# A change to a kernel

A Trainium2 kernel in raw Bass. Each change is traced through the code before it is run; then its result is given, and at the end why.

## The inputs

From the reference program:

~~~python
D_MODEL = 1024
BATCH = 1
SEQ = 256
DEPTH = 2
N_MEM = 256
CONV_WIDTH = D_MODEL
CONV_KERNEL = 31
DIFF_HEADS = 8
DIFF_HEAD_DIM = D_MODEL // DIFF_HEADS // 2
ATTN_WIDTH = DIFF_HEADS * 2 * DIFF_HEAD_DIM
IN_COLS = 2 * CONV_WIDTH + 3 * ATTN_WIDTH + 2 * D_MODEL
Q_BLOCK = 128
ROPE_THETA = 10000.0
X_HEADS = 4
X_HEAD_DIM = D_MODEL // X_HEADS
N_GROUPS = 4
EXPERTS_PER_GROUP = 8
N_EXPERTS = N_GROUPS * EXPERTS_PER_GROUP
TOP_K = 2
EXPERT_FF = D_MODEL // 2
MOE_BLOCK = 128
RMS_EPS = 1e-6
LN_EPS = 1e-5
kernel_name = 'hybrid_conformer_diffattn_hmoe_encoder'
_drawn_inputs = setup_inputs
def setup_inputs(seed: int = 0) -> dict:
    key = jax.random.key(seed)
    ks = iter(jax.random.split(key, 40))
    def w(shape, fan_in):
        return jax.random.normal(next(ks), shape, jnp.float32) * (fan_in ** -0.5)
    def gain(shape):
        return 1.0 + 0.02 * jax.random.normal(next(ks), shape, jnp.float32)
    def small(shape, s):
        return s * jax.random.normal(next(ks), shape, jnp.float32)
    L, D = DEPTH, D_MODEL
    return {
        'x': jax.random.normal(next(ks), (BATCH, SEQ, D), jnp.float32),
        'mem': jax.random.normal(next(ks), (BATCH, N_MEM, D), jnp.float32),
        'positions': jnp.broadcast_to(jnp.arange(SEQ, dtype=jnp.int32), (BATCH, SEQ)),
        'norm_mix_g': gain((L, D)),
        'w_in': w((L, D, IN_COLS), D),
        'conv_dw': w((L, CONV_KERNEL, CONV_WIDTH), CONV_KERNEL),
        'conv_db': small((L, CONV_WIDTH), 0.02),
        'conv_ln_g': gain((L, CONV_WIDTH)),
        'conv_ln_b': small((L, CONV_WIDTH), 0.02),
        'w_conv_out': w((L, CONV_WIDTH, D), CONV_WIDTH),
        'lam_q1': small((L, DIFF_HEAD_DIM), 0.1),
        'lam_k1': small((L, DIFF_HEAD_DIM), 0.1),
        'lam_q2': small((L, DIFF_HEAD_DIM), 0.1),
        'lam_k2': small((L, DIFF_HEAD_DIM), 0.1),
        'subln_g': gain((L, 2 * DIFF_HEAD_DIM)),
        'w_attn_out': w((L, ATTN_WIDTH, D), ATTN_WIDTH),
        'w_out': w((L, D, D), D),
        'norm_mem_g': gain((L, D)),
        'norm_x_g': gain((L, D)),
        'w_xq': w((L, D, D), D),
        'w_xkv': w((L, D, 2 * D), D),
        'w_xo': w((L, D, D), D),
        'norm_ffn_g': gain((L, D)),
        'w_group': w((L, D, N_GROUPS), D),
        'b_group': small((L, N_GROUPS), 0.01),
        'w_router': w((L, D, N_EXPERTS), D),
        'b_router': small((L, N_EXPERTS), 0.01),
        'w1': w((L, N_EXPERTS, D, EXPERT_FF), D),
        'w3': w((L, N_EXPERTS, D, EXPERT_FF), D),
        'w2': w((L, N_EXPERTS, EXPERT_FF, D), EXPERT_FF),
        'final_norm_g': gain((D,)),
    }
def setup_inputs(seed=0):
    import zlib
    import numpy as np
    out = dict(_drawn_inputs(seed))
    spreads = {}
    factors = {'norm_x_g': 5.616, 'b_group': 3.303, 'final_norm_g': 2.925}
    for name, (base, spread) in spreads.items():
        noise = np.random.default_rng([zlib.crc32(name.encode()), seed]).standard_normal(out[name].shape)
        drawn = base * np.exp(spread * noise) if base else spread * noise
        out[name] = __import__('jax').numpy.asarray(drawn.astype(out[name].dtype))
    for name, factor in factors.items():
        out[name] = (out[name] * factor).astype(out[name].dtype)
    return out
~~~

## The kernel

This version passes the check below. Parts that the changes do not touch are left out, as marked.

~~~python
import math
from contextlib import ExitStack
import numpy as np
import concourse.bass as bass
from concourse import mybir
P = 128
F32 = mybir.dt.float32
F32R = mybir.dt.float32r
I32 = mybir.dt.int32
ALU = mybir.AluOpType
ACT = mybir.ActivationFunctionType
AX = mybir.AxisListType
LAYERS = 2
T = 256
TT = T // P
D = 1024
DC = D // P
KERN = 31
PAD = KERN // 2
# ... lines 20 to 27 left out
SLAB = 512
RING = 6
PAIRS = EXPERTS // 2
# ... lines 31 to 38 stand in the diff
K_SUB = K_RB + NR
# ... lines 40 to 44 left out
C_MEAN = C_TRI + P
# ... lines 46 to 49 left out
C_MLO = C_INVF + 1
# ... lines 51 to 57 stand in the diff
MAGIC = 12582912.0
# ... lines 59 to 65 stand in the diff
LATE_STEPS = 2 * (4 - EARLY) + 2
LAND = 2
# ... lines 68 to 101 stand in the diff
    return WHERE[job][0]
def turn(job):
    return WHERE[job][1]
# ... lines 105 to 109 left out
class Chain:
    def __init__(self, eng, sem):
        self.eng, self.sem, self.n = eng, sem, 0
    def note(self, ins):
        ins.then_inc(self.sem, 1)
        self.n += 1
        return self.n
    def after(self, n):
        self.eng.wait_ge(self.sem, n)
    def link(self, ins):
        self.after(self.note(ins))
def constants():
# ... lines 122 to 124 left out
    for b in range(0, P, 2 * HALF):
        for d in range(HALF):
            c[b + HALF + d, C_ROT + b + d] = -1.0
# ... lines 128 to 133 stand in the diff
    step = np.float32(-math.log(10000.0))
    c[:, C_INVF] = np.exp(step * (p % HALF).astype(np.float32) / np.float32(HALF))
# ... lines 136 to 141 left out
def encoder(nc, consts, x, mem, positions, norm_mix_g, w_in, conv_dw, conv_db, conv_ln_g, conv_ln_b, w_conv_out,
# ... lines 143 to 145 left out
    with ExitStack() as ctx:
        def sb(name, shape, dt=F32):
            return ctx.enter_context(nc.sbuf_tensor(name, shape, dt))
        def sem(name):
            return ctx.enter_context(nc.semaphore(name))
        ring = sb("ring", [P, RING, DC * SLAB])
# ... lines 152 to 158 stand in the diff
        cst = sb("cst", [P, NCON])
        pk = sb("pk", [P, LAYERS, NPK])
        cur = sb("cur", [P, NPK])
# ... lines 162 to 168 stand in the diff
        operand_bytes = DC * T * 4
        wsplit = nc.alloc_sbuf_tensor_at("weight_split", [P, SPLITS, 2, DC * P], F32R,
                                         offset=ring_at + LAND * DC * SLAB * 4).ap()
# ... lines 172 to 176 left out
        u_s = o_s = m_s = x_s = (xsplit[:, 0], xsplit[:, 1])
        mem_s = xo_s = (xsplit[:, 2], xsplit[:, 3])
        conv_s = (conv_hi, conv_lo)
        def chunks(i):
# ... lines 181 to 188 stand in the diff
        kT = chunks(2)
        merged = chunks(2)
        v = rows(3)
        xv = rows(3)
# ... lines 193 to 201 left out
        mean_m = cst[:, C_MEAN:C_MEAN + P]
        iota = cst[:, C_IOTA:C_IOTA + CAP]
        par = cur[:, 0:K_WR].rearrange("p (c r) -> p c r", c=DC)
# ... lines 205 to 216 left out
        sg = wk(0, 2, 2, T)
# ... lines 218 to 220 left out
        E = wk(0, 2, 2, T)
# ... lines 222 to 228 left out
        ss = small[:, 82:84]
        xnm = small[:, 84:92].rearrange("p (s c) -> p s c", s=XHEADS)
        xsm = small[:, 92:100].rearrange("p (s c) -> p s c", s=XHEADS)
# ... lines 232 to 237 stand in the diff
        def rt(*shape):
            n = int(np.prod(shape))
# ... lines 240 to 288 left out
        cst_in, x_in, par_in, pos_in, mem_in, lam_in, sub_in, router_in = (sem(n) for n in (
            "consts_in", "x_in", "params_in", "pos_in", "mem_in", "lambdas_in", "subln_in", "router_params_in"))
        st_rows, st_mss, st_mvar, st_msq, st_mn, st_mt, st_mg, st_msto = (sem("setup_" + n) for n in (
            "rows_turned", "mem_squares", "mem_variance", "mem_root", "mem_normed", "mem_turned",
            "mem_scaled", "mem_stored"))
        st_ang, st_cs, st_dot, st_exp, st_ch = (sem("setup_" + n) for n in (
            "angles", "sincos", "lambda_dots", "lambda_exps", "vector_chain"))
        mt_in, mem_ready = sem("mem_t_in"), sem("layer_mem_ready")
        layer_end, layer_go = sem("layer_end"), sem("layer_go")
        first_slot_seen = sem("first_slot_seen")
        np_ready, np_seen = sem("passes_ready"), sem("passes_seen")
        layer_clear = sem("layer_clear")
        sel_ready, spread_ready, xg_done, gt_done, xe_ready, scat_ready, up_half, up_done, up_out, upt_done, silu_ready, \
            upt_ready, y_done, y_out, added = (sem("moe_" + n) for n in (
                "select_ready", "spread_ready", "gathered", "spread_turned", "tokens_ready", "scatter_ready",
                "up_first_half", "up_done", "up_out", "up_turned", "silu_ready", "hidden_ready", "down_done", "down_out", "added"))
# ... lines 305 to 312 stand in the diff
        w_hi, w_lo, w_used = sem("weights_high"), sem("weights_low"), sem("weights_used")
        hi_ready, lo_ready, mem_hi, mem_lo, conv_hi_ready, conv_lo_ready, m_hi, xo_hi = (sem(n) for n in (
            "operand_high_ready", "operand_low_ready", "memory_high", "memory_low", "conv_high_ready",
            "conv_low_ready", "merged_high", "cross_high"))
        n_ss, n_var, n_root, n_inv, n_ready, n_turned = (sem("norm_" + n) for n in (
# ... lines 318 to 325 stand in the diff
            "scores", "max_ready", "exp_ready", "mix_ready", "mix_turned", "mix_columns", "values", "rows_out"))
        gate_raw, gate_ready, o_var, o_root, o_norm = (sem(n) for n in (
            "gates_raw", "gates_ready", "subln_variance", "subln_root", "subln_ready"))
        xk_ready, xv_ready, merged_ready, h_ready, xq_ready = (sem(n) for n in (
            "xk_ready", "xv_ready", "merged_ready", "h_ready", "xq_ready"))
        xs_full, xnm_ready, xexp_ready, xp_ready, xt_full, xt_ready, xo_ready = (sem("cross_" + n) for n in (
# ... lines 332 to 335 left out
        cleared = range(first_sem.num, last_sem.num + 1)
        block = ctx.enter_context(nc.Block())
        def slab_source(name, L):
            kind, half = name[:-1], int(name[-1])
            c = {"a": 0, "g": D, "q": 2 * D, "k": 3 * D, "v": 4 * D, "gc": 5 * D, "ga": 6 * D}
            if kind in c:
                w, c0 = w_in, c[kind]
            elif kind in ("xk", "xv"):
                w, c0 = w_xkv, D * (kind == "xv")
            else:
                w, c0 = {"co": w_conv_out, "ao": w_attn_out, "wo": w_out, "xq": w_xq, "xo": w_xo}[kind], 0
# ... lines 347 to 351 left out
            return slot(PAIR_SLOTS[j])
# ... lines 353 to 359 stand in the diff
            return w[:, 2 * c:2 * c + 2, :] if by_rows(SLABS[n]) else w[:, :, c * P:(c + 1) * P]
# ... lines 361 to 364 left out
        def _(sp):
# ... lines 366 to 372 stand in the diff
                return w[L, e, k * D // 2:(k + 1) * D // 2, :].rearrange("(c p) n -> p c n", p=P)
            def experts(L, i, skip=0, waited=False):
                n = sp.snap(m)
                ups = [(w1, 2 * i), (w3, 2 * i), (w1, 2 * i + 1), (w3, 2 * i + 1)]
                def left(early, step):
                    steps = EARLY_STEPS if early else LATE_STEPS
                    sp.wait_ge(freed[0 if early else 1], (n + L) * steps + (steps + step + 1))
# ... lines 380 to 425 left out
        def _(pool):
# ... lines 427 to 434 left out
            for i in range(LAYERS):
                src = memT[:].rearrange("p c t -> p (c t)") if i == 0 else big[:, 1 + i, :]
# ... lines 437 to 442 stand in the diff
                                       ALU.subtract).then_inc(w_lo, 1)
                    if k == SPLITS - 1:
                        pool.wait_ge(mem_lo, 4)
                        pool.wait_ge(st_msto, 16 * LAYERS)
                        pool.dma_start(memT[:], mem_t_dram[L].rearrange("p (c t) -> p c t", c=DC)).then_inc(mt_in, 16)
                    if k % QUARTERS == QUARTERS - 1:
                        pool.wait_ge(w_lo, k + 1)
                        pool.sem_inc(split_out, 1)
# ... lines 451 to 459 left out
                pool.sem_inc(mem_ready, 1)
                pool.sem_inc(layer_end, 1)
                pool.wait_ge(layer_go, L + 1)
# ... lines 463 to 466 left out
        def _(act):
# ... lines 468 to 479 stand in the diff
                                  lv[i].partition_broadcast(P)).then_inc(lam_in, 16)
            for i in range(LAYERS):
# ... lines 482 to 502 left out
            with act.Fori(0, LAYERS) as L:
# ... lines 504 to 514 left out
                def ahead(job):
                    split_to(LAST_QUARTER[job] + SPLITS)
# ... lines 517 to 547 left out
                def out(job, dst, ready, n, func=ACT.Copy, scale=1.0):
                    if job in LAST_QUARTER:
                        ahead(job)
                    evac(job, dst, func, scale).then_inc(ready, 1)
                    act.wait_ge(ready, n)
                    act.sem_inc(free[bank(job)], 1)
                split_to(1)
                act.wait_ge(mem_ready, L + 1)
                for j in range(4):
                    act.activation(mem_s[0][:, 2 * j:2 * j + 2, :], memT[:, 2 * j:2 * j + 2, :],
                                   ACT.Copy).then_inc(mem_hi, 1)
# ... lines 559 to 562 left out
                for j in range(2):
                    out(f"xk.{j}", xkT[:, 2 * j:2 * j + 2, :], xk_ready, j + 1)
# ... lines 565 to 573 stand in the diff
                    else:
                        act.wait_ge(glu_ready, 4)
# ... lines 576 to 581 stand in the diff
                for s in range(ATTN_STEPS + 1):
                    if s < ATTN_STEPS:
# ... lines 584 to 587 left out
                        for c in range(2):
                            ins = act.activation(E[:, s % 2, c, :], ps[:, score_banks(s) + c, 0:T], ACT.Exp,
                                                 bias=nmx[:, s, c:c + 1], accum_out=sm[:, s, c:c + 1])
# ... lines 591 to 594 left out
                    if s >= 5 and s % 4 == 1 or s == ATTN_STEPS:
# ... lines 596 to 600 left out
                        act.activation(o_all[:, 4 * g:4 * g + 4, :].rearrange("p s e -> p (s e)"), ps[:, VALUE_BANK, :],
                                       ACT.Copy).then_inc(o_ready, 1)
                split_to(QUARTERS * SLABS.index("xk1") + 4)
                act.wait_ge(o_var, 1)
                act.activation(ssq, ssq, ACT.Sqrt).then_inc(o_root, 1)
                out("xk.2", xkT[:, 4:6, :], xk_ready, 3)
                for j in range(4):
# ... lines 608 to 628 stand in the diff
                scale_rows(1, [1])
                for j in range(2):
                    out(f"xv.{j}", xv[:, j % 2, 0:SLAB], xv_ready, j + 1)
# ... lines 632 to 634 left out
                def xexp(hd):
                    act.wait_ge(xnm_ready, hd + 1)
                    for s in range(TT):
                        act.activation(E[:, hd % 2, s, :], ps[:, 4 + hd % 2, s * T:(s + 1) * T], ACT.Exp,
                                       bias=xnm[:, hd, s:s + 1], accum_out=xsm[:, hd, s:s + 1]).then_inc(xexp_ready, 1)
# ... lines 640 to 697 left out
                act.wait_ge(layer_go, L + 1)
# ... lines 699 to 702 left out
            act.activation(ss, ss, ACT.Sqrt).then_inc(fin_sq, 1)
# ... lines 704 to 710 stand in the diff
# ... lines 711 to 761 left out
            with dve.Fori(0, LAYERS) as L:
                ch = Chain(dve, dch)
                def both(job):
                    return ps[:, bank(job), :].rearrange("p (c t) -> p c t", c=2)
# ... lines 766 to 790 left out
                def turned_low(kind, dst, row, n):
                    for c in range(DC):
                        low(f"{kind}{c // 2}", dst, c, 1, (hi_ready, n + 2 * (c // 2) + 2), par[:, c, row:row + 1], lo_ready)
                        if c % 2:
                            dve.wait_ge(lo_ready, n + c + 1)
                            dve.sem_inc(free[bank(f"{kind}{c // 2}")], 1)
                for j in range(4):
                    dve.wait_ge(mem_hi, j + 1)
                    dve.tensor_tensor(mem_s[1][:, 2 * j:2 * j + 2, :], memT[:, 2 * j:2 * j + 2, :],
                                      mem_s[0][:, 2 * j:2 * j + 2, :].bitcast(F32), ALU.subtract).then_inc(mem_lo, 1)
                dve.tensor_copy(cur[:, 0:K_WR], pk[:, L, 0:K_WR]).then_inc(cur_ready, 1)
# ... lines 802 to 833 stand in the diff
                dve.wait_ge(st_msto, 16 * LAYERS)
                cos2 = rope_cs[:, 0:1, :].to_broadcast([P, 2, T])
                sin2 = rope_cs[:, 1:2, :].to_broadcast([P, 2, T])
                for j in range(8):
# ... lines 838 to 851 stand in the diff
                                      negate=True).then_inc(nm_ready, 1)
                dve.wait_ge(rope_ready, 8)
                row_max(0)
                for s in range(ATTN_STEPS):
# ... lines 856 to 866 left out
                    dve.scalar_tensor_tensor(amix[:, s % 2, :], E[:, s % 2, 0, :], rc[:, 0:1], etmp, ALU.mult,
                                             ALU.add).then_inc(a_ready, 1)
                    if s % 2 == 1:
                        job = f"gate.{s // 2}"
                        g, j = ((gate_c, s // 2) if s < 8 else (gate_a, s // 2 - 4))
                        dve.wait_ge(full[bank(job)], turn(job))
# ... lines 873 to 880 stand in the diff
                ch.link(dve.tensor_reduce(ssq, sqo, AX.X, ALU.add))
                dve.tensor_scalar(ssq, ssq, 1.0 / P, LN_EPS, ALU.mult, ALU.add).then_inc(o_var, 1)
                dve.wait_ge(o_root, 1)
# ... lines 884 to 906 stand in the diff
                mg = {}
                for j in range(4):
                    job = f"ao.{j}"
                    dve.wait_ge(full[bank(job)], turn(job))
# ... lines 911 to 913 left out
                    dve.sem_inc(free[bank(job)], 1)
# ... lines 915 to 1070 left out
        def _(pe):
            prow = big[:, 0, :].rearrange("p (l d) -> p l d", l=LAYERS)
# ... lines 1073 to 1079 stand in the diff
                                        ident[0:ROWS, 0:ROWS])
            last.then_inc(st_rows, 1)
            def turn_rows(dst, src, j):
                for c in range(2):
                    for s in range(TT):
                        last = pe.transpose(dst[:, c * T + s * P:c * T + (s + 1) * P],
                                            src[:, s, (2 * j + c) * P:(2 * j + c + 1) * P], ident)
                return last
# ... lines 1088 to 1094 left out
            with pe.Fori(0, LAYERS) as L:
                def begin(job):
                    if turn(job) > 1:
                        pe.wait_ge(free[bank(job)], turn(job) - 1)
                    return ps[:, bank(job), :]
# ... lines 1100 to 1124 left out
                def col_jobs(kind, slab, jobs, xs, after=None, have=None):
                    q = QUARTERS * SLABS.index(slab)
                    for n, j in enumerate(jobs):
                        job = f"{kind}{j}"
                        dst = begin(job)
                        for c in range(2):
                            columns(dst[:, c * T:(c + 1) * T], q + 2 * n + c, xs, job if c else None,
                                    have if n == c == 0 else None)
                        if after:
                            after(j)
                def row_jobs(kind, slab, jobs, xs, after=None, have=None):
                    q0 = QUARTERS * SLABS.index(slab)
                    dst = [begin(f"{kind}{j}") for j in jobs]
                    for c in range(QUARTERS):
                        q = q0 + c
# ... lines 1140 to 1146 stand in the diff
                                pe.matmul(dst[s], xh, hi[:, k, :], start=(c == 0 and k == 0), stop=False)
                                pe.matmul(dst[s], xl, hi[:, k, :], start=False, stop=False)
                        settle()
                        pe.wait_ge(w_lo, q + 1)
                        for s in range(TT):
                            for k in range(2):
                                last = pe.matmul(dst[s], xs[0][:, 2 * c + k, s * P:(s + 1) * P], lo[:, k, :],
                                                 start=False, stop=(c == QUARTERS - 1 and k == 1))
                            if c == QUARTERS - 1 and s < TT - 1:
                                last.then_inc(full[bank(f"{kind}{jobs[s]}")], 1)
                        used(last, f"{kind}{jobs[-1]}" if c == QUARTERS - 1 else None)
                        if after and c == 0:
                            after()
                def turn_norm(kind, src):
                    for j in range(4):
                        job = f"{kind}{j}"
                        turn_rows(begin(job), src, j).then_inc(full[bank(job)], 1)
                col_jobs("xk.", "xk0", (0, 1), mem_s, have=(mem_lo, 0, 2))
                settle()
# ... lines 1166 to 1185 stand in the diff
# ... lines 1186 to 1226 left out
                def xk_job(j):
                    dst = begin(f"xk.{j}")
                    for c in range(2):
                        columns(dst[:, c * T:(c + 1) * T], QUARTERS * SLABS.index("xk1") + 2 * (j - 2) + c, mem_s,
# ... lines 1231 to 1243 stand in the diff
                    for c in range(2):
                        for s in range(TT):
                            last = pe.transpose(dst[:, c * T + s * P:c * T + (s + 1) * P],
# ... lines 1247 to 1261 stand in the diff
                pe.wait_ge(n_ready, 2)
# ... lines 1263 to 1307 left out
                for hd in range(2, XHEADS + 2):
                    if hd < XHEADS:
                        xscores(hd)
# ... lines 1311 to 1317 stand in the diff
                pe.wait_ge(h_ready, 8)
# ... lines 1319 to 1424 left out
~~~

## The check

Each version is built for the chip and then run in the instruction-level simulator with its race detector on. The run must end, and the outputs must be finite and agree with the reference within bounds. A version can fail by a data race, a semaphore race, a deadlock, NaN or inf, wrong values, a read of memory that it has not written, or a refusal by the build. The simulator fills memory that was never written with NaN and refuses most reads of bytes that still belong to an earlier tile. The race detector takes semaphore waits and drains, with what follows from them, as order. Queue order serves between TensorE's matmuls and transposes, except in the row-tile case below; on another engine it does not order a compute instruction's write after an earlier compute instruction's read, whatever the distance. It also counts as data races, when nothing orders them, two engines on one PSUM bank and 32-partition quadrant, reads included; two matmuls from different row tiles of one tiling mode into one bank and quadrant; and two Pool instructions in which different Q7 cores both read or both write the same 16 partitions, the cores being counted from each operand's start partition. A wait on an engine's compute instruction covers its earlier compute instructions. Most reads of SBUF or PSUM bytes last written under another tensor's name are refused, padding included.

## Change 1, to the kernel above

~~~diff
--- before.py
+++ after.py
@@ -31,8 +31,8 @@
 CAP = 32
 MAX_PASSES = T // CAP
 HALVES = D // SLAB
-R_DB, R_LNG, R_LNB, R_MIX, R_MEM, R_X, R_FFN = range(KERN, KERN + 7)
-ROWS = KERN + 7
+R_LNG, R_LNB, R_MIX, R_MEM, R_X, R_FFN = range(6)
+ROWS = 6
 NR = GROUPS + EXPERTS
 K_WR = DC * ROWS
 K_RB = K_WR + DC * NR
@@ -51,7 +51,13 @@
 C_MHI = C_MLO + 1
 C_LAM = C_MHI + 1
 C_OML = C_LAM + LAYERS
-NCON = C_OML + LAYERS
+TURNS = 80
+PERIOD = 2 * TURNS
+PROD = 3 * TURNS // 2
+C_FWD = C_OML + LAYERS
+C_INV = C_FWD + 3 * 2 * PROD
+C_TAPS = C_INV + 2 * P
+NCON = C_TAPS + 2 * PROD
 RMS_EPS = 1e-6
 LN_EPS = 1e-5
 TWO_PI = (6.28125, 0.0019350051879882812, 3.019916e-07)
@@ -59,7 +65,6 @@
 SIN_MAX = 3.1415925
 SLABS = ["xk0", "a0", "g0", "a1", "g1", "q0", "q1", "k0", "k1", "v0", "v1", "gc0", "gc1", "ga0", "ga1",
          "xk1", "ao0", "ao1", "co0", "co1", "wo0", "wo1", "xv0", "xv1", "xq0", "xq1", "xo0", "xo1"]
-TAPS = ((7, 22, 5, 2), (3, 2, 14), 2)
 PAIR_SLOTS = [4, 0, 1, 2, 3, 5]
 EARLY = 3
 EARLY_STEPS = 2 * EARLY
@@ -68,34 +73,39 @@
 QUARTERS = 4
 SPLITS = 4
 NQ = QUARTERS * len(SLABS)
-TURN = 4
+BANKS = 8
 def pairs(name):
     return [f"{name}{j}" for j in range(4)]
 ATTN_STEPS = HEADS * TT
-JOBS = (["xk.0", "xk.1"] + pairs("nm") + ["a.0", "a.1", "g.0", "g.1", "a.2", "a.3", "g.2", "g.3"] + pairs("q.") + pairs("k.")
-        + pairs("v."))
+EARLY_JOBS = (["xk.0", "xk.1"] + pairs("nm") + pairs("wf") + ["a.0", "a.1", "g.0", "g.1", "a.2", "a.3", "g.2", "g.3"]
+              + pairs("f.0") + ["q.0"] + pairs("f.1") + ["q.1", "q.2", "y.0", "y.1", "q.3", "y.2", "y.3", "k.0", "k.1", "k.2"]
+              + pairs("ct") + ["k.3"] + pairs("v."))
+JOBS = list(EARLY_JOBS)
 for _j in range(ATTN_STEPS // 2):
     JOBS += [f"gate.{_j}"]
-JOBS += ["xk.2", "mean"] + pairs("oT") + ["xk.3", "var"] + pairs("ao.") + pairs("co.") + pairs("wo.")
+JOBS += ["xk.2"] + pairs("oT") + ["xk.3"] + pairs("ao.") + pairs("co.") + pairs("wo.")
 JOBS += ["xv.0", "xv.1"] + pairs("nx") + ["xv.2", "xv.3"] + pairs("xq.") + pairs("px") + pairs("xo.") + pairs("nf")
 JOBS += ["router", "rank"]
 def banks_of_jobs():
-    where, used, last = {}, [0] * TURN, -1
-    for job in JOBS:
-        n = TURN // 2 if job.startswith("gate") else TURN
-        last = (last + 1) % n
-        used[last] += 1
-        where[job] = (last, used[last])
+    where, used, at = {}, [0] * BANKS, [-1] * BANKS
+    for n, job in enumerate(JOBS):
+        banks = (0, 1, 2, 3, 4, 6, 7) if job in EARLY_JOBS else (0, 1) if job.startswith("gate") else (0, 1, 2, 3)
+        b = min(banks, key=lambda x: at[x])
+        at[b] = n
+        used[b] += 1
+        where[job] = (b, used[b])
     return where
 WHERE = banks_of_jobs()
 def last_quarters():
     at = {}
-    for kind in ("a", "g", "q", "k", "xk", "ao", "co", "xq"):
+    for kind in ("q", "k", "xk", "ao", "co", "xq"):
         for j in range(4):
             at[f"{kind}.{j}"] = QUARTERS * SLABS.index(f"{kind}{j // 2}") + (1, 3)[j % 2]
-    for kind in ("v", "xv", "wo", "xo"):
+    for kind in ("a", "g", "v", "xv", "wo", "xo"):
         for j in range(4):
             at[f"{kind}.{j}"] = QUARTERS * SLABS.index(f"{kind}{j // 2}") + 3
+    for j in range(4):
+        at[f"wf{j}"] = at["xk.1"]
     return at
 LAST_QUARTER = last_quarters()
 def bank(job):
@@ -128,6 +138,24 @@
             c[b + d, C_ROT + b + HALF + d] = 1.0
     c[:, C_TRI:C_TRI + P] = (p[:, None] < p[None, :]) / D
     c[:, C_MEAN:C_MEAN + P] = 1.0 / D
+    angle = np.pi * (2 * np.arange(TURNS) + 1) / PERIOD
+    zero = np.zeros_like(angle)
+    def forward(n):
+        return np.concatenate([np.cos(angle * n) + np.sin(angle * n), np.cos(angle * n), np.sin(angle * n)])
+    span = P + KERN - 1
+    for m, shift in enumerate((PAD, PAD + P, PAD - P)):
+        for t in range(P):
+            if 0 <= t + shift < span:
+                c[t, C_FWD + m * 2 * PROD:C_FWD + (m + 1) * 2 * PROD] = forward(t + shift)
+    for t in range(P):
+        cos, sin = np.cos(angle * t) * 2 / PERIOD, np.sin(angle * t) * 2 / PERIOD
+        back = np.concatenate([cos + sin, sin, -cos])
+        c[0:PROD, C_INV + t] = back[0:PROD]
+        c[0:PROD, C_INV + P + t] = back[PROD:]
+        c[PROD, C_INV + t] = 1.0
+    for k in range(KERN):
+        re, im = np.cos(angle * k), -np.sin(angle * k)
+        c[k, C_TAPS:C_TAPS + 2 * PROD] = np.concatenate([re, im - re, re + im])
     c[:, C_IOTA:C_IOTA + CAP] = np.arange(CAP)
     c[:, C_THR:C_THR + MAX_PASSES - 1] = CAP * np.arange(1, MAX_PASSES)
     c[:, C_DESC:C_DESC + EXPERTS] = EXPERTS - np.arange(EXPERTS)
@@ -152,7 +180,6 @@
         ring_at = nc.sbuf_base - RING * DC * SLAB * 4
         h = sb("h", [P, TT, D])
         uT = sb("uT", [P, DC, T])
-        glu_pad = sb("glu_pad", [P, DC, T + 2 * PAD + 2])
         big = sb("big", [P, 7, DC * T])
         big_at = nc.sbuf_base - 7 * DC * T * 4
         memT = sb("memT", [P, DC, T])
@@ -162,7 +189,6 @@
         rope_cs = sb("rope_cs", [P, 2, T])
         work = sb("work", [P, 2304])
         small = sb("small", [P, 224])
-        rs_ln = sb("rs_ln", [P, T])
         npass_i = sb("npass_i", [P, 1], I32)
         ps = ctx.enter_context(nc.psum_tensor("ps", [P, 8, SLAB], F32))
         quarter_bytes = 2 * DC * P * 4
@@ -181,8 +207,14 @@
             return big[:, i, :].rearrange("p (c t) -> p c t", c=DC)
         def rows(i):
             return big[:, i, :].rearrange("p (s d) -> p s d", s=TT)
-        glu = glu_pad[:, :, PAD:PAD + T]
-        sq = chunks(1)
+        glu = rows(5)
+        y_conv = rows(5)
+        prods = (rows(4), rows(0))
+        taps_in = big[0:KERN, 4, 0:D]
+        taps_f = rows(6)
+        fwd = [[cst[:, C_FWD + m * 2 * PROD:C_FWD + (m + 1) * 2 * PROD] for m in ms] for ms in ((0, 1), (2, 0))]
+        inv = (cst[0:PROD + 1, C_INV:C_INV + P], cst[0:PROD, C_INV + P:C_INV + 2 * P])
+        taps_m = cst[0:KERN, C_TAPS:C_TAPS + 2 * PROD]
         xkT = uT
         conv = chunks(0)
         qT = chunks(1)
@@ -232,6 +264,9 @@
         cnt1 = small[:, 100:101]
         thr7 = small[:, 101:108]
         mss = small[:, 112:114]
+        ln_stats = small[:, 120:144].rearrange("p (s h w) -> p s h w", s=TT, h=HALVES)
+        ln_mv = small[:, 144:148].rearrange("p (s w) -> p s w", s=TT)
+        ln_rs = small[:, 148:150]
         ahead_buf = [[big[:, b, :].rearrange("p (c n) -> p c n", c=DC // 2) for b in half] for half in ((0, 5), (1, 2))]
         rbuf = work
         roff = [0]
@@ -305,8 +340,8 @@
         fin_g, fin_ss, fin_var, fin_sq, fin_ch, fin_out, out_done = (sem("final_" + n) for n in (
             "gain_in", "squares", "variance", "root", "chain", "rows_ready", "stored"))
         first_sem = sem("bank_full_0")
-        full = [first_sem] + [sem(f"bank_full_{b}") for b in range(1, TURN)]
-        free = [sem(f"bank_free_{b}") for b in range(TURN)]
+        full = [first_sem] + [sem(f"bank_full_{b}") for b in range(1, BANKS)]
+        free = [sem(f"bank_free_{b}") for b in range(BANKS)]
         dch, ach = sem("vector_chain"), sem("scalar_chain")
         cur_ready = sem("layer_params_ready")
         ups_used = sem("layer_up_halves_used")
@@ -318,8 +353,9 @@
             "squares", "variance", "root", "root_inverse", "first_rows_ready", "columns_ready"))
         n_ready_act = sem("norm_other_rows_ready")
         sig_ready, glu_ready = sem("glu_sigmoid_ready"), sem("glu_ready")
-        conv_ready, ln_xc, ln_sq, ln_var, ln_root, ln_y, ln_out = (sem(n) for n in (
-            "conv_ready", "ln_centred", "ln_squared", "ln_variance", "ln_root", "ln_scaled", "ln_silu_ready"))
+        taps_landed, taps_ready, conv_y, ln_var, ln_root, ln_y, ln_out = (sem(n) for n in (
+            "conv_taps_landed", "conv_taps_transformed", "conv_rows_ready", "ln_variance", "ln_root", "ln_scaled",
+            "ln_silu_ready"))
         qraw_ready, rope_full, rope_ready = sem("rope_raw_ready"), sem("rope_turned"), sem("rope_ready")
         v_ready = sem("v_ready")
         s_full, nm_ready, exp_ready, a_ready, at_full, at_ready, pv_full, o_ready = (sem("attn_" + n) for n in (
@@ -353,7 +389,7 @@
         def down_slot(j):
             return ring[:, PAIR_SLOTS[j], :].rearrange("p (c n) -> p c n", c=FC)
         def by_rows(name):
-            return name[:-1] in ("v", "xv", "wo", "xo")
+            return name[:-1] in ("a", "g", "v", "xv", "wo", "xo")
         def landed_quarter(q):
             n, c = q // QUARTERS, q % QUARTERS
             w = slot(n % LAND)
@@ -366,7 +402,7 @@
             sp.dma_start(memN, mem[0].rearrange("(s p) d -> p s d", p=P)).then_inc(mem_in, 16)
             sp.dma_start(h[:], x[0].rearrange("(s p) d -> p s d", p=P)).then_inc(x_in, 16)
             sp.wait_ge(cst_in, 16)
-            sp.wait_ge(par_in, 16 * 8)
+            sp.wait_ge(par_in, 16 * 6)
             m = sp.alloc_register("sp_unit")
             sp.reg_mov(m, 0)
             def up_half_source(w, L, e, k):
@@ -437,6 +473,10 @@
                 pool.dma_start(mem_t_dram[(i - 1) % LAYERS], src).then_inc(st_msto, 16)
             pool.sem_inc(mem_ready, 1)
             with pool.Fori(0, LAYERS) as L:
+                pool.dma_start(taps_in, conv_dw[L]).then_inc(taps_landed, 16)
+                for b in range(TT):
+                    pool.dma_start(prods[0][PROD:PROD + 1, b, :],
+                                   conv_db[L].rearrange("(o d) -> o d", o=1)).then_inc(taps_landed, 16)
                 for k in range(NQ):
                     pool.wait_ge(w_hi, k + 1)
                     pool.tensor_tensor(split_quarter(k, 1), landed_quarter(k), split_quarter(k, 0).bitcast(F32),
@@ -468,12 +508,9 @@
             act.dma_start(work[:, 0:T].bitcast(I32), positions[0].partition_broadcast(P)).then_inc(pos_in, 16)
             act.dma_start(cst[:], consts).then_inc(cst_in, 16)
             prow = big[:, 0, :].rearrange("p (l d) -> p l d", l=LAYERS)
-            for s, r0, r1 in ((conv_dw.rearrange("l k d -> k l d"), 0, KERN), (conv_db, R_DB, R_DB + 1),
-                              (conv_ln_g, R_LNG, R_LNG + 1), (conv_ln_b, R_LNB, R_LNB + 1),
-                              (norm_mix_g, R_MIX, R_MIX + 1), (norm_mem_g, R_MEM, R_MEM + 1),
-                              (norm_x_g, R_X, R_X + 1), (norm_ffn_g, R_FFN, R_FFN + 1)):
-                s = s if r1 - r0 > 1 else s.rearrange("(o l) d -> o l d", o=1)
-                act.dma_start(prow[r0:r1], s).then_inc(par_in, 16)
+            for row, s in ((R_LNG, conv_ln_g), (R_LNB, conv_ln_b), (R_MIX, norm_mix_g), (R_MEM, norm_mem_g),
+                           (R_X, norm_x_g), (R_FFN, norm_ffn_g)):
+                act.dma_start(prow[row:row + 1], s.rearrange("(o l) d -> o l d", o=1)).then_inc(par_in, 16)
             for j, lv in enumerate((lam_q1, lam_k1, lam_q2, lam_k2)):
                 for i in range(LAYERS):
                     act.dma_start(work[:, 1024 + (i * 4 + j) * 64:1024 + (i * 4 + j + 1) * 64],
@@ -565,9 +602,32 @@
                 act.wait_ge(cur_ready, 1)
                 turned_high("nm", u_s, R_MIX)
                 for j in range(4):
+                    ahead(f"wf{j}")
+                    b = bank(f"wf{j}")
+                    act.wait_ge(full[b], turn(f"wf{j}"))
+                    act.activation(taps_f[0:PROD, j // 2, (j % 2) * SLAB:(j % 2 + 1) * SLAB], ps[0:PROD, b, :],
+                                   ACT.Copy).then_inc(taps_ready, 1)
+                    act.wait_ge(taps_ready, j + 1)
+                    act.sem_inc(free[b], 1)
+                for j in range(4):
                     if j >= 2:
                         act.wait_ge(glu_ready, j - 1)
                     out(f"g.{j}", sg[:, j % 2].rearrange("p c t -> p (c t)"), sig_ready, j + 1, ACT.Sigmoid)
+                def y_out(half):
+                    for b in range(TT):
+                        out(f"y.{2 * half + b}", y_conv[:, b, half * SLAB:(half + 1) * SLAB], conv_y, 2 * half + b + 1)
+                def silu_columns():
+                    for j in range(4):
+                        b = bank(f"ct{j}")
+                        act.wait_ge(full[b], turn(f"ct{j}"))
+                        for c in range(2):
+                            n = 2 * j + c
+                            ins = act.activation(conv[:, n, :], ps[:, b, c * T:(c + 1) * T], ACT.Silu,
+                                                 bias=par[:, n, R_LNB:R_LNB + 1], scale=par[:, n, R_LNG:R_LNG + 1])
+                            if c == 0:
+                                ins.then_inc(ln_out, 1)
+                            else:
+                                ins.then_inc(free[b], 1)
                 for j in range(8):
                     if j >= 2:
                         act.wait_ge(rope_ready, j - 1)
@@ -576,6 +636,15 @@
                     job = f"q.{j}" if j < 4 else f"k.{j - 4}"
                     out(job, qraw[:, j % 2].rearrange("p c t -> p (c t)"), qraw_ready, j + 1,
                         scale=0.125 if j < 4 else 1.0)
+                    if job == "q.2":
+                        y_out(0)
+                    if job == "q.3":
+                        y_out(1)
+                    if job == "k.0":
+                        act.wait_ge(ln_var, 1)
+                        act.activation(ln_rs, ln_rs, ACT.Sqrt).then_inc(ln_root, 1)
+                    if job == "k.2":
+                        silu_columns()
                 for j in range(4):
                     out(f"v.{j}", v[:, j % 2, (j // 2) * SLAB:(j // 2 + 1) * SLAB], v_ready, j + 1)
                 act.wait_ge(rope_ready, 8)
@@ -608,21 +677,14 @@
                     act.wait_ge(full[bank(f"oT{j}")], turn(f"oT{j}"))
                     act.activation(o_s[0][:, 2 * j:2 * j + 2, :], ps[:, bank(f"oT{j}"), :].rearrange("p (c t) -> p c t", c=2),
                                    ACT.Copy, scale=sub_col).then_inc(hi_ready, 1)
-                act.wait_ge(ln_xc, 1)
-                act.activation(sq, conv, ACT.Square).then_inc(ln_sq, 1)
                 out("xk.3", xkT[:, 6:8, :], xk_ready, 4)
                 for j, g in enumerate((gate_c, gate_a)):
                     act.wait_ge(gate_raw, 4 * (j + 1))
                     act.activation(g, g, ACT.Sigmoid).then_inc(gate_ready, 1)
-                act.wait_ge(ln_var, 1)
-                act.activation(rs_ln[:], rs_ln[:], ACT.Sqrt).then_inc(ln_root, 1)
-                ahead("ao.0")
-                act.wait_ge(ln_y, 1)
-                for c in range(DC):
-                    act.activation(conv[:, c, :], conv[:, c, :], ACT.Silu, bias=par[:, c, R_LNB:R_LNB + 1],
-                                   scale=par[:, c, R_LNG:R_LNG + 1]).then_inc(ln_out, 1)
                 ahead("ao.1")
-                act.wait_ge(ln_out, DC)
+                act.wait_ge(ln_out, 4)
+                for j in range(4):
+                    act.wait_ge(free[bank(f"ct{j}")], turn(f"ct{j}"))
                 act.activation(conv_s[0], conv, ACT.Copy).then_inc(conv_hi_ready, 1)
                 ahead("wo.3")
                 squares(1)
@@ -704,7 +766,6 @@
         @block.vector
         def _(dve):
             sc = Chain(dve, st_ch)
-            dve.memset(glu_pad[:], 0.0)
             dve.wait_ge(pos_in, 16)
             dve.wait_ge(cst_in, 16)
             posf = wk(256, T)
@@ -802,32 +863,46 @@
                 dve.wait_ge(cur_ready, 1)
                 norm(0)
                 turned_low("nm", u_s, R_MIX, 0)
-                conv_last = {}
-                taps = [(c0, t) for c0 in range(0, DC, 2) for t in range(KERN)]
-                def conv_taps(n, have):
-                    for _ in range(n):
-                        if not taps or taps[0][0] // 2 >= have:
-                            return
-                        c0, t = taps.pop(0)
-                        for c in (c0, c0 + 1):
-                            src, wt = glu_pad[:, c, t:t + T], par[:, c, t:t + 1]
-                            if t == 0:
-                                dve.wait_ge(glu_ready, c0 // 2 + 1)
-                                ins = dve.tensor_scalar(conv[:, c, :], src, wt, par[:, c, R_DB:R_DB + 1], ALU.mult, ALU.add)
-                            else:
-                                ch.after(conv_last[c])
-                                ins = dve.scalar_tensor_tensor(conv[:, c, :], src, wt, conv[:, c, :], ALU.mult, ALU.add)
-                            if not taps and c == c0 + 1:
-                                ins.then_inc(conv_ready, 1)
-                            else:
-                                conv_last[c] = ch.note(ins)
-                for j in range(4):
+                def gated(j):
+                    job, s, half = f"a.{j}", j % 2, j // 2
                     dve.wait_ge(sig_ready, j + 1)
-                    dve.wait_ge(full[bank(f"a.{j}")], turn(f"a.{j}"))
-                    dve.tensor_tensor(glu[:, 2 * j:2 * j + 2, :], both(f"a.{j}"), sg[:, j % 2], ALU.mult).then_inc(glu_ready, 1)
+                    dve.wait_ge(full[bank(job)], turn(job))
+                    dve.tensor_tensor(glu[:, s, half * SLAB:(half + 1) * SLAB], ps[:, bank(job), :],
+                                      sg[:, j % 2].rearrange("p c t -> p (c t)"), ALU.mult).then_inc(glu_ready, 1)
                     dve.wait_ge(glu_ready, j + 1)
-                    dve.sem_inc(free[bank(f"a.{j}")], 1)
-                    conv_taps(TAPS[0][j], j + 1)
+                    dve.sem_inc(free[bank(job)], 1)
+                def products(half):
+                    for b in range(TT):
+                        for r in range(2):
+                            job = f"f.{half}{2 * b + r}"
+                            dve.wait_ge(full[bank(job)], turn(job))
+                            if half == 0 and b == 0:
+                                dve.wait_ge(taps_ready, 4)
+                            cols = slice(half * SLAB, (half + 1) * SLAB)
+                            dve.tensor_tensor(prods[r][0:PROD, b, cols], ps[0:PROD, bank(job), :], taps_f[0:PROD, r, cols],
+                                              ALU.mult).then_inc(free[bank(job)], 1)
+                def row_stats():
+                    dve.wait_ge(conv_y, 4)
+                    for s in range(TT):
+                        for half in range(HALVES):
+                            n = ch.note(dve.bn_stats(ln_stats[:, s, half, :], y_conv[:, s, half * SLAB:(half + 1) * SLAB]))
+                    ch.after(n)
+                    for s in range(TT):
+                        n = ch.note(dve.bn_aggr(ln_mv[:, s, :], ln_stats[:, s].rearrange("p h w -> p (h w)")))
+                    ch.after(n)
+                    dve.tensor_scalar(ln_rs, ln_mv[:, :, 1], LN_EPS, None, ALU.add).then_inc(ln_var, 1)
+                def row_scale():
+                    dve.wait_ge(ln_root, 1)
+                    ch.link(dve.reciprocal(ln_rs, ln_rs))
+                    for s in range(TT):
+                        dve.tensor_scalar(y_conv[:, s, :], y_conv[:, s, :], ln_mv[:, s, 0:1], ln_rs[:, s:s + 1], ALU.subtract,
+                                          ALU.mult).then_inc(ln_y, 1)
+                gated(0)
+                gated(1)
+                gated(2)
+                gated(3)
+                products(0)
+                products(1)
                 dve.wait_ge(router_in, 16 * 4 * LAYERS)
                 dve.tensor_copy(cur[:, K_WR:NPK], pk[:, L, K_WR:NPK]).then_inc(cur_ready, 1)
                 dve.wait_ge(cur_ready, 2)
@@ -838,14 +913,17 @@
                     job = f"q.{j}" if j < 4 else f"k.{j - 4}"
                     dst = (qT if j < 4 else kT)[:, 2 * (j % 4):2 * (j % 4) + 2, :]
                     dve.wait_ge(qraw_ready, j + 1)
+                    if j >= 1:
+                        dve.wait_ge(rope_ready, j)
                     k1 = ch.note(dve.tensor_tensor(rt1, qraw[:, j % 2], cos2, ALU.mult))
-                    conv_taps(TAPS[1][0], 4)
                     dve.wait_ge(rope_full, j + 1)
                     k2 = ch.note(dve.tensor_tensor(rt2, ps[:, ROPE_BANK, :].rearrange("p (c t) -> p c t", c=2), sin2, ALU.mult))
                     ch.after(k2)
                     dve.tensor_tensor(dst, rt1, rt2, ALU.add).then_inc(rope_ready, 1)
-                    conv_taps(TAPS[1][1], 4)
-                conv_taps(TAPS[1][2], 4)
+                    if j == 2:
+                        row_stats()
+                    if j == 3:
+                        row_scale()
                 def row_max(s):
                     dve.wait_ge(s_full, s + 1)
                     dve.tensor_reduce(nmx[:, s, :], ps[:, score_banks(s):score_banks(s) + 2, 0:T], AX.X, ALU.max,
@@ -873,8 +951,6 @@
                         dve.tensor_copy(g[:, 2 * j:2 * j + 2, :], both(job)).then_inc(gate_raw, 1)
                         dve.wait_ge(gate_raw, s // 2 + 1)
                         dve.sem_inc(free[bank(job)], 1)
-                    conv_taps(TAPS[2], 4)
-                conv_taps(len(taps), 4)
                 dve.wait_ge(o_ready, 4)
                 sqo = big[:, 1, :].rearrange("p (s e) -> p s e", s=ATTN_STEPS)
                 ch.link(dve.tensor_tensor(sqo, o_all, o_all, ALU.mult))
@@ -884,23 +960,10 @@
                 ch.link(dve.reciprocal(ssq, ssq))
                 dve.tensor_tensor(o_all, o_all, ssq.unsqueeze(2).to_broadcast([P, ATTN_STEPS, P]),
                                   ALU.mult).then_inc(o_norm, 1)
-                dve.wait_ge(full[bank("mean")], turn("mean"))
-                dve.wait_ge(conv_ready, 1)
-                mu = ps[:, bank("mean"), 0:T].unsqueeze(1).to_broadcast([P, DC, T])
-                dve.tensor_tensor(conv, conv, mu, ALU.subtract).then_inc(ln_xc, 1)
-                dve.wait_ge(ln_xc, 1)
-                dve.sem_inc(free[bank("mean")], 1)
                 for j in range(4):
                     low(f"oT{j}", o_s, 2 * j, 2, (hi_ready, DC + j + 1), sub_col, lo_ready)
                     dve.wait_ge(lo_ready, DC + j + 1)
                     dve.sem_inc(free[bank(f"oT{j}")], 1)
-                dve.wait_ge(full[bank("var")], turn("var"))
-                dve.tensor_scalar(rs_ln[:], ps[:, bank("var"), 0:T], LN_EPS, None, ALU.add).then_inc(ln_var, 1)
-                dve.wait_ge(ln_var, 1)
-                dve.sem_inc(free[bank("var")], 1)
-                dve.wait_ge(ln_root, 1)
-                ch.link(dve.reciprocal(rs_ln[:], rs_ln[:]))
-                dve.tensor_tensor(conv, conv, rs_ln[:].unsqueeze(1).to_broadcast([P, DC, T]), ALU.mult).then_inc(ln_y, 1)
                 dve.wait_ge(conv_hi_ready, 1)
                 dve.tensor_tensor(conv_s[1], conv, conv_s[0].bitcast(F32), ALU.subtract).then_inc(conv_lo_ready, 1)
                 dve.wait_ge(gate_ready, 2)
@@ -1073,7 +1136,7 @@
             pe.sem_inc(freed[0], EARLY_STEPS)
             pe.sem_inc(freed[1], LATE_STEPS)
             pe.wait_ge(cst_in, 16)
-            pe.wait_ge(par_in, 16 * 8)
+            pe.wait_ge(par_in, 16 * 6)
             for i in range(LAYERS):
                 for c in range(DC):
                     last = pe.transpose(ps[:, 4 + i, c * ROWS:(c + 1) * ROWS], prow[0:ROWS, i, c * P:(c + 1) * P],
@@ -1140,7 +1203,7 @@
                         hi, lo = split_quarter(q, 0), split_quarter(q, 1)
                         pe.wait_ge(w_hi, q + 1)
                         if have is not None:
-                            pe.wait_ge(have, c + 1)
+                            pe.wait_ge(have[0], have[1] + (c + 1) * have[2])
                         for s in range(TT):
                             for k in range(2):
                                 xh, xl = (d[:, 2 * c + k, s * P:(s + 1) * P] for d in xs)
@@ -1166,20 +1229,65 @@
                 pe.wait_ge(n_ready, 1)
                 pe.wait_ge(n_ready_act, 1)
                 turn_norm("nm", uN)
-                col_jobs("a.", "a0", (0, 1), u_s, have=(lo_ready, 0, 1))
-                col_jobs("g.", "g0", (0, 1), u_s)
-                col_jobs("a.", "a1", (2, 3), u_s)
-                col_jobs("g.", "g1", (2, 3), u_s)
+                def taps_transform():
+                    pe.wait_ge(taps_landed, 16 * 3)
+                    for r in range(2):
+                        for half in range(HALVES):
+                            job = f"wf{2 * r + half}"
+                            dst = begin(job)
+                            pe.matmul(dst[0:PROD, :], taps_m[:, r * PROD:(r + 1) * PROD],
+                                      taps_in[:, half * SLAB:(half + 1) * SLAB], start=True,
+                                      stop=True).then_inc(full[bank(job)], 1)
+                def forward(half):
+                    for b in range(TT):
+                        for r in range(2):
+                            job = f"f.{half}{2 * b + r}"
+                            dst = begin(job)
+                            pe.wait_ge(glu_ready, 2 * half + 2)
+                            for s in range(TT):
+                                last = pe.matmul(dst[0:PROD, :], fwd[b][s][:, r * PROD:(r + 1) * PROD],
+                                                 glu[:, s, half * SLAB:(half + 1) * SLAB], start=(s == 0), stop=(s == TT - 1))
+                            last.then_inc(full[bank(job)], 1)
+                def backward(half):
+                    for b in range(TT):
+                        job = f"y.{2 * half + b}"
+                        dst = begin(job)
+                        for r in range(2):
+                            pe.wait_ge(free[bank(f"f.{half}{2 * b + r}")], turn(f"f.{half}{2 * b + r}"))
+                            last = pe.matmul(dst, inv[r], prods[r][0:PROD + 1 - r, b, half * SLAB:(half + 1) * SLAB],
+                                             start=(r == 0), stop=(r == 1))
+                        last.then_inc(full[bank(job)], 1)
+                def turn_conv():
+                    pe.wait_ge(ln_y, TT)
+                    for j in range(4):
+                        turn_rows(begin(f"ct{j}"), y_conv, j).then_inc(full[bank(f"ct{j}")], 1)
+                taps_transform()
+                row_jobs("a.", "a0", (0, 1), u_s, have=(lo_ready, 0, 2))
+                row_jobs("g.", "g0", (0, 1), u_s)
+                row_jobs("a.", "a1", (2, 3), u_s)
+                row_jobs("g.", "g1", (2, 3), u_s)
+                forward(0)
                 def rotate(j):
                     pe.wait_ge(qraw_ready, j + 1)
                     if j >= 1:
                         pe.wait_ge(rope_ready, j)
                     pe.matmul(ps[:, ROPE_BANK, :], rot, qraw[:, j % 2].rearrange("p c t -> p (c t)"), start=True,
                               stop=True).then_inc(rope_full, 1)
-                col_jobs("q.", "q0", (0, 1), u_s, lambda j: rotate(j - 1) if j else None)
-                col_jobs("q.", "q1", (2, 3), u_s, lambda j: rotate(j - 1))
-                col_jobs("k.", "k0", (0, 1), u_s, lambda j: rotate(j + 3))
-                col_jobs("k.", "k1", (2, 3), u_s, lambda j: rotate(j + 3))
+                def after_q(j):
+                    if j == 0:
+                        forward(1)
+                    else:
+                        rotate(j - 1)
+                    if j >= 2:
+                        backward(j - 2)
+                def after_k(j):
+                    rotate(j + 3)
+                    if j == 2:
+                        turn_conv()
+                col_jobs("q.", "q0", (0, 1), u_s, after_q)
+                col_jobs("q.", "q1", (2, 3), u_s, after_q)
+                col_jobs("k.", "k0", (0, 1), u_s, after_k)
+                col_jobs("k.", "k1", (2, 3), u_s, after_k)
                 row_jobs("v.", "v0", (0, 1), u_s, lambda: rotate(7))
                 row_jobs("v.", "v1", (2, 3), u_s)
                 settle()
@@ -1231,13 +1339,6 @@
                                 f"xk.{j}" if c else None)
                     settle()
                 xk_job(2)
-                def channel_mean(job, src):
-                    dst = begin(job)
-                    for c in range(DC):
-                        last = pe.matmul(dst[:, 0:T], mean_m, src[:, c, :], start=(c == 0), stop=(c == DC - 1))
-                    last.then_inc(full[bank(job)], 1)
-                pe.wait_ge(conv_ready, 1)
-                channel_mean("mean", conv)
                 pe.wait_ge(o_norm, 1)
                 for j in range(4):
                     dst = begin(f"oT{j}")
@@ -1247,15 +1348,13 @@
                                                 o_all[:, (2 * j + c) * TT + s, :], ident)
                     last.then_inc(full[bank(f"oT{j}")], 1)
                 xk_job(3)
-                pe.wait_ge(ln_sq, 1)
-                channel_mean("var", sq)
                 pe.wait_ge(lo_ready, DC + 4)
                 col_jobs("ao.", "ao0", (0, 1), o_s)
                 col_jobs("ao.", "ao1", (2, 3), o_s)
                 pe.wait_ge(conv_lo_ready, 1)
                 col_jobs("co.", "co0", (0, 1), conv_s)
                 col_jobs("co.", "co1", (2, 3), conv_s)
-                row_jobs("wo.", "wo0", (0, 1), m_s, have=merged_ready)
+                row_jobs("wo.", "wo0", (0, 1), m_s, have=(merged_ready, 0, 1))
                 row_jobs("wo.", "wo1", (2, 3), m_s)
                 row_jobs("xv.", "xv0", (0, 1), mem_s)
                 settle()
@@ -1311,7 +1410,7 @@
                     if hd - 1 < XHEADS:
                         xturn(hd - 1)
                     xvalues(hd - 2)
-                row_jobs("xo.", "xo0", (0, 1), xo_s, have=xo_ready)
+                row_jobs("xo.", "xo0", (0, 1), xo_s, have=(xo_ready, 0, 1))
                 row_jobs("xo.", "xo1", (2, 3), xo_s)
                 settle()
                 pe.sem_inc(freed[1], LATE_STEPS)
~~~

### Trace

1. Diff in order.
- Conv rows leave the parameter pack (ROWS 38 to 6).
- NCON gains C_FWD, C_INV, C_TAPS.
- Jobs use 7 banks early, by least recent use, with 8 full/free semaphores.
- `a` and `g` become row slabs.
- `glu_pad` and `rs_ln` go. `glu`/`y_conv` sit in big slot 5, `prods` in slots 4 and 0, `taps_in` in 4, `taps_f` in 6, LN statistics in small 120:150.
- Pool loads taps and bias.
- ScalarE copies taps, y and silu; VectorE does products and statistics; TensorE does transforms.
- Mean and var jobs go.

2. Is the transform right? With A, B the cosine and sine sums of x and C, S those of the taps, the products are p1=(A+B)C, p2=-A(C+S), p3=B(C-S). The wanted correlation is (AC+BS)cos - (AS-BC)sin. Here AC+BS = p1-p3 and AS-BC = -(p1+p2), giving p1(cos+sin)+p2 sin-p3 cos, which is `back`. The odd frequencies make the period 160 negacyclic. n-k runs from -30 to 157 and t from 0 to 127, so an alias would need n-k = t±160, outside that range. The shifts PAD, PAD+P, PAD-P match `((0, 1), (2, 0))`. The scale 2/160 is right.

3. Shapes. 3·80 = 240 = 2·PROD. `inv[0]` has 121 rows, and row 120 is 1.0 against the bias row in `prods[0][PROD:PROD+1]`. `inv[1]` has 120, matching `PROD + 1 - r`. Products write partitions 0:120, so the bias survives. All operands are fp32, N=512 is one bank, and TensorE reads SBUF only. bn_stats uses 512 columns and 6 outputs: 2·2·6 = 24 fits 120:144.

4. Space: cst grows 1216·4 = 4864 bytes. glu_pad frees 9216, rs_ln 1024, and pk/cur 3·256·4 = 3072. The total shrinks. Semaphores grow by 8 (banks 4 to 7, twice) with the seven conv/LN names replaced one for one.

5. Banks by hand: early jobs cycle through 0,1,2,3,4,6,7. Index 0 xk.0 in 0; nm0-3 in 2,3,4,6; wf0-3 in 7,0,1,2; a.0,a.1 in 3,4; g.0,g.1 in 6,7; a.2,a.3 in 0,1; g.2,g.3 in 2,3; f.00-03 in 4,6,7,0; q.0 in 1; f.10-13 in 2,3,4,6; q.1,q.2 in 7,0; y.0,y.1 in 1,2; q.3 in 3; y.2,y.3 in 4,6; k.0-2 in 7,0,1; ct0-3 in 2,3,4,6; k.3 in 7; v.0-3 in 0,1,2,3. TensorE begins them in that order: after_q(0) gives forward(1), after_q(2) backward(0), after_k(2) ct. Turns therefore agree.

6. Can attention scores write 4, 6 or 7 too early? The last owners are ct2, ct3, k.3. ScalarE runs silu before k.3's evacuation, and rope_ready 8 follows k.3. If the unseen score code waits on rope_ready 8, these are covered. v.2 and v.3 in banks 2 and 3 leave before ScalarE's first exp, which precedes amix. The score and rope bank numbers are left out; skipping bank 5 fits a rope bank there.

7. Deadlock through weights: `ahead` splits to LAST+4. g.0 now has LAST 11, count 15; quarter 14 needs quarter 10 used, inside g0, whose begins need nm3 (bank 6) and wf0 (bank 7) free, both earlier. g.2 has LAST 19, count 23, needing 18 used; g.3's bank 3 needs a.0 freed by gated(0), after sig_ready 1. That closes.

8. Column jobs seem to finish late, through `settle`. q.2 would be settled in q.3. After q.2, rotate(1) wants qraw_ready 2 and backward(0) wants the products: neither wants q.2. After q.3, rotate(2) wants qraw_ready 3 and rope_ready 2, and ScalarE and VectorE reach them since products(1) needs only f.1*. VectorE then stops at j=2 for conv_y 4: ScalarE needs q.3 full, and even if that came only through the settle in k.0, k.0's bank 7 was freed by q.1. At j=3 row_scale wants ln_root, given after k.0's evacuation; k.0 settles in k.1, whose quarter 30 is split by ahead(q.3)=31. rope_ready 4 is posted before row_scale, so rotate(4) is free.

9. ct: begins want y.1, q.3, y.2, y.3 freed, all before ln_y. k.2 then settles in k.3 (quarter 34, count 35 from k.1); silu follows it, then k.3, rotate(7), v. v.2 and v.3 want ct0 and ct1 freed by silu's second instruction. No cycle. Removing ahead("ao.0") leaves ahead("ao.1")=71, needing quarter 66 used, which depends on lo_ready and banks 0 and 1 only.

10. Buffer hazards. products overwrite taps_in in slot 4: `dve.wait_ge(taps_ready, 4)` follows all four wf matmuls. y overwrites glu half 0: full of y.0 follows forward(0) on TensorE. silu writes slot 0 over prods[1]: it waits for ct, after ln_y, conv_y and backward. DVE in-place scaling follows bn_stats through `ch.after(n)`. rt1's reuse, once ordered by the tap chain, has `dve.wait_ge(rope_ready, j)`. sg reuse keeps glu_ready j-1.

11. Three Pool DMAs share taps_landed, but the wait is 48, the full sum; the Trainium skill's DMA page says only the full increment means all data landed. TensorE's wait also covers the bias row. Are earlier users of slot 4 finished? Later layers start after layer_go. In layer 0, and for uN's place, the lines are left out, and so are other users of small 114:224.

12. `have` tuples: a.0 waits lo_ready 2,4,6,8, which are the two chunks per quarter; merged_ready and xo_ready keep step 1. par_in drops to 16·6 at both printed waits, against six DMAs. conv_hi waits ln_out 4 and the ct frees, covering all eight silu instructions.

13. Removed waits: glu_pad's memset has no reader left; conv_ready, ln_xc and ln_sq have no printed waiter. fp32 transform rounding is about that of the old chain.

14. Weighing: no printed line fails. The riskiest access is the early DMA into slot 4 and its reuse by products, closed inside the layer by `pe.wait_ge(taps_landed, 16 * 3)` and `dve.wait_ge(taps_ready, 4)`. The unseen aliases of slot 4 and small leave some risk of a race. A pass is expected.

Verdict before the run: it passes the check (chance of passing: 76 in 100).

### Result

The version failed with a semaphore race.

~~~text
SemaphoreRace: Pool (I-5693) drains, which waits for semaphore $211  to reach 96, the software DGE's count for the DMAs it queued on it, but the semaphore is at 0 after being decremented or cleared by DVE (I-2520) without a dma_reset: on hardware Pool is still waiting (dma_reset the semaphore before clearing it).
~~~

## Trying a fix

The drain belongs to Pool and expects 96; the semaphore was cleared to 0 by DVE. Semaphore $211 is likely `taps_landed`: per layer Pool queues one taps DMA and `TT` = 2 bias DMAs, each `then_inc(taps_landed, 16)`, so 3·16·2 layers = 96. The change created `taps_landed` after `first_sem`, likely inside `cleared`, the range from `first_sem` to `last_sem` that DVE likely clears each layer. The software DGE's count continues across layers and never returns to 0. Step 11 checked only one layer's 48. The repair must let this count run on: create the semaphore before `first_sem`, beside Pool's other per-layer DMA semaphore `mt_in`, and make the single wait on it grow by 48 per layer. The other printed Pool DMAs increment `st_msto` and `mt_in`, `mt_in` already standing before `first_sem`.

~~~diff
--- before.py
+++ after.py
@@ -330,4 +330,5 @@
             "angles", "sincos", "lambda_dots", "lambda_exps", "vector_chain"))
         mt_in, mem_ready = sem("mem_t_in"), sem("layer_mem_ready")
+        taps_landed = sem("conv_taps_landed")
         layer_end, layer_go = sem("layer_end"), sem("layer_go")
         first_slot_seen = sem("first_slot_seen")
@@ -354,6 +355,6 @@
         n_ready_act = sem("norm_other_rows_ready")
         sig_ready, glu_ready = sem("glu_sigmoid_ready"), sem("glu_ready")
-        taps_landed, taps_ready, conv_y, ln_var, ln_root, ln_y, ln_out = (sem(n) for n in (
-            "conv_taps_landed", "conv_taps_transformed", "conv_rows_ready", "ln_variance", "ln_root", "ln_scaled",
+        taps_ready, conv_y, ln_var, ln_root, ln_y, ln_out = (sem(n) for n in (
+            "conv_taps_transformed", "conv_rows_ready", "ln_variance", "ln_root", "ln_scaled",
             "ln_silu_ready"))
         qraw_ready, rope_full, rope_ready = sem("rope_raw_ready"), sem("rope_turned"), sem("rope_ready")
@@ -1231,5 +1232,5 @@
                 turn_norm("nm", uN)
                 def taps_transform():
-                    pe.wait_ge(taps_landed, 16 * 3)
+                    pe.wait_ge(taps_landed, L * (16 * 3) + 16 * 3)
                     for r in range(2):
                         for half in range(HALVES):
~~~

With the semaphore outside `cleared`, it reaches 48 in the first layer and 96 in the second, which is what Pool's drain expects, and TensorE waits for 48 and then 96. The second layer's increments follow `layer_go`, likely after TensorE's first wait. The number of semaphores is unchanged, and loop arithmetic in waits already exists. The remaining risk is a second fault hidden by this one, in left-out users of slot 4 or `small`. Chance of passing: 77 in 100.

The patched version passed the check.

The run confirms that moving `taps_landed` and growing its wait, taken together, pass the check; neither part was run alone, and no chip was used. The patch cures the fault and gives up no printed overlap or part of the change. The try guessed at the left-out clearing line, and said so. Its "must let this count run on" is too strong, and its "never returns to 0" holds only without a dma_reset: the message names dma_reset as the way to reset before a clear.

## Why change 1 failed

The deciding rule comes from the message: a semaphore on which the software DGE counts its DMAs, and whose count a later Pool drain waits for, is to be dma_reset before it is cleared, as the message puts it. Before the change, the taps and bias were loaded once in setup by ScalarE's queue on `par_in`, declared before `first_sem`. In change 1 DVE's clear came without one, and by the message Pool would still be waiting on hardware. With the semaphore moved but without the new wait, the second layer's wait for 48 would pass at once on the first layer's count.

The trace in hindsight. Step 11 missed the fault. It checked that "the wait is 48, the full sum", which is correct within one layer. It did not ask what returns the semaphore to 0 for the next layer, and whether the software DGE's own count follows. Step 4 came close with "the seven conv/LN names replaced one for one": the count is right, but one replacement puts a Pool DMA semaphore among names declared after `first_sem`.

The printed code showed the contrast. `mt_in`, incremented by `pool.dma_start(memT[:], ...)` once per layer, and `st_msto` are both declared before `first_sem`, outside `cleared`. A new Pool DMA semaphore placed after `first_sem` departed from that. The software DGE's own count is the part that only the message states.

Step 14's "no printed line fails" was false: the declaration of `taps_landed` and the `cleared` range are both printed. Its riskiest access, slot 4, raised no fault in the run of the patched version.

To carry over. When a change adds a Pool-issued DMA, find whether anything clears or decrements the semaphore that it increments. Either a dma_reset comes before that, or the semaphore is left to run on; in a loop its waits then grow by what each pass adds.
